# A change to a kernel

A Trainium2 kernel in Tile. Each change is traced through the code before it is run; then its result is given, and at the end why.

## The inputs

From the reference program:

~~~python
D_MODEL = 1024
BATCH = 1
SEQ = 1024
DEPTH = 1
DEC_BATCH = 8
DEC_SEQ = 1
PAST_LEN = 8192
PAGE_SIZE = 128
HEAD_DIM = 64
C_RWKV = 3 * D_MODEL // 8
C_HGRN = 3 * D_MODEL // 8
C_LRU = D_MODEL - C_RWKV - C_HGRN
D_MIX = C_RWKV + C_HGRN + C_LRU
RWKV_HEADS = C_RWKV // HEAD_DIM
HGRN_HEADS = C_HGRN // HEAD_DIM
HGRN_KDIM = 64
HGRN_FDIM = HGRN_HEADS * HGRN_KDIM
HGRN_CHUNK = 64
LRU_BLOCKS = 4
LRU_BLOCK = C_LRU // LRU_BLOCKS
CONV_WIDTH = 4
LRU_C = 8.0
W_LORA = 64
A_LORA = 64
G_LORA = 128
RWKV_COLS = 3 * C_RWKV + W_LORA + A_LORA + G_LORA
HGRN_COLS = 2 * HGRN_FDIM + 2 * C_HGRN
LRU_COLS = 2 * C_LRU
C_IN = RWKV_COLS + HGRN_COLS + LRU_COLS
D_FF = 4 * D_MODEL
NORM_EPS = 1e-6
GN_EPS = 64e-5
kernel_name = 'hybrid_rwkv7_hgrn2_rglru_decode_step'
F32 = jnp.float32
_first_inputs = setup_inputs
_narrow_inputs = setup_inputs
~~~

The reference program's inputs, by name, type and shape:

~~~text
x_prompt: float32 [1, 1024, 1024]
x_sample: float32 [8, 1, 1024]
state_wkv: float32 [1, 8, 6, 64, 64]
state_shift: float32 [1, 8, 1024]
state_hgrn: float32 [1, 8, 6, 64, 64]
state_lru: float32 [1, 8, 256]
state_conv: float32 [1, 8, 3, 256]
norm1_g: float32 [1, 1024]
w_in: float32 [1, 1024, 3456]
mu_shift: float32 [1, 1408]
rwkv_w0: float32 [1, 384]
rwkv_w_up: float32 [1, 64, 384]
rwkv_a0: float32 [1, 384]
rwkv_a_up: float32 [1, 64, 384]
rwkv_g_up: float32 [1, 128, 384]
rwkv_k_k: float32 [1, 384]
rwkv_k_a: float32 [1, 384]
rwkv_r_k: float32 [1, 6, 64]
rwkv_ln_w: float32 [1, 384]
rwkv_ln_b: float32 [1, 384]
hgrn_lb: float32 [1, 384]
hgrn_norm_g: float32 [1, 384]
lru_conv_w: float32 [1, 4, 256]
lru_conv_b: float32 [1, 256]
lru_wa: float32 [1, 4, 64, 64]
lru_ba: float32 [1, 256]
lru_wx: float32 [1, 4, 64, 64]
lru_bx: float32 [1, 256]
lru_lambda: float32 [1, 256]
w_out: float32 [1, 1024, 1024]
norm2_g: float32 [1, 1024]
mlp_w1: float32 [1, 1024, 4096]
mlp_w2: float32 [1, 4096, 1024]
final_g: float32 [1024]
~~~

## The kernel

This version passes the check below. Parts that the changes do not touch are left out, as marked.

~~~python
import math
from contextlib import ExitStack
import concourse.bass as bass
import concourse.tile as tile
from concourse import mybir
from concourse.masks import make_identity
from concourse._compat import with_exitstack
F32 = mybir.dt.float32
F32R = mybir.dt.float32r
I32 = mybir.dt.int32
AF = mybir.ActivationFunctionType
ALU = mybir.AluOpType
AX = mybir.AxisListType
PSUM = bass.MemoryType.PSUM
P = 128
D = 1024
KT = 8
T = 1024
NB = 8
TS = T + NB
TP = TS + NB
CH = ((0, 512), (512, 256), (768, 264))
HT = 512
HW = HT + NB
QT = 256
NQ = QT // 64
C = 64
NCK = HT // C
EPS = 1e-6
GN_EPS = 64e-5
DECAY = 0.5 * math.exp(-0.5)
FF = 4096
FB = 4
RPM, HPM = 6, 8
L_EV, L_OPS, D1, D2, D3, D4, D5, D6, D7, D8, D9, D10, D11, D12, D13, D14, D15, D16, D17, D18, D19, D20, D21, D22, D23, D24, D25, D26, D27, D28, D29, D30, D31, D32, D33, D34, D35, D36, D37, D38, D39, D40, D41, D42, L_N0, L_RB = 1.59, 2.88, 2, 10.6, 3.9, 1.6, 1.6, 1.6, 6.4, 1.6, 0.5, 1.6, 4.5, 2.08, 2.6, 1.6, 1.6, 1.4, 1.4, 3.04, 6, 1.6, 1.5, 3, 1.45, 2, 3, 0.8, 2, 2.6, 4, 4, 4, 1.6, 1.6, 6.31, 1.6, 3.3, 3, 0.99, 9.63, 1.6, 2.2, 1.1, 7.82, 0.54
N_WARM = 10
FIRST = tuple(f"in{col}_0" for col in (1152, 1280))
PRI = [-100, 0, 0, 300, 300, 300, 100, 300]
ORDER = [[(x[0], int(x[1])) for x in half.split()] for half in ("r0 w0 l0 h0 r1 l1 h1 r2 h2", "w0 r0 h0 r1 h1 l0 r2 h2 l1")]
NFB = FF // (FB * P)
COL_R, COL_K, COL_V, COL_WA, COL_G = 0, 384, 768, 1152, 1280
COL_HQ, COL_HF, COL_HI, COL_HG = 1408, 1792, 2176, 2560
COL_LX, COL_LG = 2944, 3200
@with_exitstack
def kernel_body(ctx: ExitStack, tc: tile.TileContext, i, o):
    nc = tc.nc
    V, S, G, PE = nc.vector, nc.scalar, nc.gpsimd, nc.tensor
    act = S.activation
    const = ctx.enter_context(tc.tile_pool(name="const", bufs=1))
    psum = ctx.enter_context(tc.tile_pool(name="psum", bufs=1, space=PSUM))
    wpool = ctx.enter_context(tc.tile_pool(name="wpool", bufs=2))
    PS_BUFS = {"big": 2, "ra": 2, "ch": 1, "o": 1, "h": 2}
    def ps(tag, name):
        return psum.tile([P, 512], F32, tag=tag, name=name, bufs=PS_BUFS[tag])
    now = [0.0]
    done = {}
    def mm(out, lhsT, rhs, start=True, stop=True):
        n, m = rhs.free_size(), lhsT.free_size()
        now[0] += n / 2400 if rhs.dtype == F32R else 0.19 if n < 16 else max(n, m) / (600 if m > 64 else 800)
        PE.matmul(out, lhsT, rhs, start=start, stop=stop)
    def tr(out, in_, idn):
        now[0] += 0.11
        PE.transpose(out, in_, idn)
    def ev(key, delay=1.5):
        done[key] = now[0] + delay
    def weave(streams, filler, to_the_end=False):
        live = [[g, 0.0, None, p] for g, p in zip(streams + [filler], PRI)]
        fill = live[-1]
        def ready(s):
            if s[2] is not None:
                if callable(s[2]):
                    if not s[2]():
                        return None
                    s[1], s[2] = now[0], None
                elif s[2] in done:
                    s[1], s[2] = max(s[1], done[s[2]]), None
                else:
                    return None
            return s[1]
        while live if to_the_end else len(live) > 1:
            r = [(ready(s), q, s) for q, s in enumerate(live)]
            r = [x for x in r if x[0] is not None]
            assert r, [s[2] for s in live]
            c = [x for x in r if x[2] is not fill and x[0] <= now[0]] or [x for x in r if x[2] is fill and x[0] <= now[0]]
            if not c:
                now[0] = min(x[0] for x in r)
                continue
            s = min(c)[2]
            try:
                with tc.high_priority(offset=s[3]):
                    w = next(s[0])
            except StopIteration:
                live.remove(s)
                continue
            if isinstance(w, (int, float)):
                s[1] = now[0] + w
            else:
                s[1], s[2] = now[0], w
    def bc(ap, shape):
        return ap.to_broadcast(shape)
    mhalf = const.tile([P, 32], F32, name="mhalf")
    G.memset(mhalf, -0.5)
    def rpow(ap):
        e = mhalf[0:ap.shape[0], 0:ap.free_size()]
        G.tensor_tensor(ap, ap, e if len(ap.shape) == 2 else e.rearrange("p (a b) -> p a b", b=ap.shape[2]), op=ALU.pow)
    mixp = ctx.enter_context(tc.tile_pool(name="mixp", bufs=1, side="right"))
    mix = [mixp.tile([P, TP], F32, name=f"mix{k}") for k in range(KT)]
    XC = ((0, HT), (HT, HT + 2 * NB))
    vt = const.tile([P, i["vecs"].shape[1]], F32, name="vt")
    nc.scalar.dma_start(vt, i["vecs"])
    def x_cols(k, hf):
        return mix[k][:, XC[hf][0]:XC[hf][0] + XC[hf][1]]
    def x_load(hf, ks=range(KT), place=lambda ins: ins):
        for k in ks:
            place(nc.sync.dma_start(x_cols(k, hf), i["xt"][k * P:(k + 1) * P, XC[hf][0]:XC[hf][0] + XC[hf][1]]))
    ident = const.tile([P, P], F32, name="ident")
    make_identity(nc, ident)
    bones = const.tile([P, P], F32, name="bones")
    G.memset(bones, 0.0)
    for h in range(2):
        G.memset(bones[h * 64:h * 64 + 64, h * 64:h * 64 + 64], 1.0)
    bones2 = bones.rearrange("p (h c) -> p h c", c=64)[:, :, 0]
    cmask = const.tile([P, 9, 64], F32, name="cmask")
    id64, smask, lmask = cmask[:, 0, :], cmask[:, 1:3, :], cmask[:, 3:9, :]
    rmask = const.tile([P, NQ, C], F32, name="rmask")
    G.memset(rmask, 1.0)
    G.memset(rmask[:, :, 0:1], 0.0)
    rmask_f = rmask.rearrange("p c t -> p (c t)")
    ones = const.tile([P, 1], F32, name="ones")
    V.memset(ones, 1.0)
    def lm(l, n):
        return bc(lmask[:, l, None, :].bitcast(I32), [P, n, 64])
    at = {}
    nrow = 0
    for name, n in zip((x for x, _ in VECS), (8, 11, 3, 3, 3, 3, 3, 3, 3, 3, 3, 8, 2, 2, 2, 2, 8)):
        at[name] = nrow
        nrow += n
    def vec(name, k, n=1):
        return vt[:, at[name] + k:at[name] + k + n]
    def derived(name, src, n, m, a):
        t = const.tile([P, n], F32, name=name)
        V.tensor_scalar(t, vec(src, 0, n), m, a, op0=ALU.mult, op1=ALU.add)
        return t
    omm = derived("omm", "mu", 11, -1.0, 1.0)
    hw0 = derived("hw0", "w0", 3, 0.5, 0.0)
    ha0 = derived("ha0", "a0", 3, 0.5, 0.0)
    hka = derived("hka", "ka", 3, 0.5, 0.0)
    omka = derived("omka", "ka", 3, -0.5, 1.0)
    hhg = derived("hhg", "hg", 3, 0.5, 0.0)
    hba = derived("hba", "ba", 2, 0.5, 0.0)
    hbx = derived("hbx", "bx", 2, 0.5, 0.0)
    lb = const.tile([P, 3], F32, name="lb")
    lb2 = const.tile([P, 3], F32, name="lb2")
    fA = const.tile([P, 3], F32, name="fA")
    fB = const.tile([P, 3], F32, name="fB")
    V.tensor_tensor(lb, vec("lb", 0, 3), vec("lb", 0, 3), op=ALU.subtract)
    act(lb, lb, AF.Exp)
    V.reciprocal(lb2, lb)
    V.tensor_tensor(lb, lb, lb2, op=ALU.mult)
    V.tensor_tensor(lb, lb, lb, op=ALU.subtract)
    V.tensor_scalar(fA, lb, -0.5, 0.5, op0=ALU.mult, op1=ALU.add)
    V.tensor_scalar(fB, lb, 0.5, 0.5, op0=ALU.mult, op1=ALU.add)
    nfA = const.tile([P, 3], F32, name="nfA")
    V.tensor_scalar(nfA, fA, -1.0, None, op0=ALU.mult)
    sp2 = const.tile([P, 2], F32, name="sp2")
    sp_e = const.tile([P, 2], F32, name="sp_e")
    sp_q = const.tile([P, 2], F32, name="sp_q")
    sp_s = const.tile([P, 2], F32, name="sp_s")
    V.tensor_scalar(sp_q, vec("lam", 0, 2), -1.0, None, op0=ALU.mult)
    V.tensor_tensor(sp_s, sp_q, vec("lam", 0, 2), op=ALU.max)
    act(sp_e, sp_s, AF.Exp, scale=-1.0)
    V.tensor_scalar(sp_s, sp_e, 2.0, None, op0=ALU.add)
    V.reciprocal(sp_s, sp_s)
    V.tensor_tensor(sp_e, sp_e, sp_s, op=ALU.mult)
    V.tensor_tensor(sp_s, sp_e, sp_e, op=ALU.mult)
    V.memset(sp2, 1.0 / 19.0)
    for n in range(17, 0, -2):
        V.tensor_tensor(sp2, sp2, sp_s, op=ALU.mult)
        V.tensor_scalar(sp2, sp2, 1.0 / n, None, op0=ALU.add)
    V.tensor_tensor(sp2, sp2, sp_e, op=ALU.mult)
    V.tensor_scalar(sp_q, sp_q, 0.0, 2.0, op0=ALU.max, op1=ALU.mult)
    V.scalar_tensor_tensor(sp2, sp2, 4.0, sp_q, op0=ALU.mult, op1=ALU.add)
    nsp2 = const.tile([P, 2], F32, name="nsp2")
    V.tensor_scalar(nsp2, sp2, -2.0, None, op0=ALU.mult)
    waup = const.tile([P, 384], F32, name="waup")
    gup = const.tile([P, 384], F32, name="gup")
    small = ctx.enter_context(tc.tile_pool(name="small", bufs=2))
    def inv_root(src, n, scale, eps, name):
        a = small.tile([P, 32], F32, tag="ir", name=f"ir_{name}", bufs=4)
        V.tensor_scalar(a[:, :n], src, scale, eps, op0=ALU.mult, op1=ALU.add)
        rpow(a[:, :n])
        return a
    def head_inv_root(sq, n, name, tag, floor, tmp):
        pc = ps(tag, f"pc_{name}")
        nt = n // P
        for t in range(nt):
            mm(pc[:, 2 * t:2 * t + 2], sq[:, t * P:(t + 1) * P], bones2)
        a = small.tile([P, 2 * nt], F32, tag="ir_kk", name=f"ir_{name}", bufs=1)
        V.tensor_scalar(a, pc[:, :2 * nt], floor, None, op0=ALU.max)
        rpow(a)
        V.tensor_copy(tmp.rearrange("p (x c) -> p x c", c=64), bc(a[:, :, None], [P, 2 * nt, 64]))
        yield D1
        pb = ps(tag, f"pb_{name}")
        for t in range(nt):
            tr(pb[:, t * P:(t + 1) * P], tmp[:, t * P:(t + 1) * P], ident)
        return pb[:, 0:n]
    def load_w(src, name, kt=KT, wpool=wpool, dst=None, parts=1):
        raw = wpool.tile([P, kt, P], F32, tag=f"raw{kt}", name=f"raw_{name}", bufs=2)
        wh, wl = dst or (wpool.tile([P, kt, P], F32R, tag=f"{q}{kt}", name=f"{q}_{name}", bufs=2) for q in ("wh", "wl"))
        for g in range(parts):
            ks = slice(g * kt // parts, (g + 1) * kt // parts)
            nc.sync.dma_start(raw[:, ks], src[:, ks])
            act(wh[:, ks], raw[:, ks], AF.Copy)
            if name in FIRST:
                V.tensor_tensor(wl[:, ks], raw[:, ks], wh[:, ks], op=ALU.subtract)
            else:
                act(wl[:, ks], wh[:, ks].bitcast(F32), AF.Copy, scale=-1.0)
                G.dma_start(wl[:, ks], src[:, ks], accum_op=ALU.add)
        return wh, wl
    def dense_steps(out, wh, wl, xh, xl, ks=range(KT), first=True, last=True):
        n = 0
        for k in ks:
            for a, b in ((wh, xh), (wh, xl), (wl, xh)):
                mm(out, a[:, k, :], b(k), start=first and n == 0, stop=last and n == 3 * len(ks) - 1)
                n += 1
                if n % 2 == 0:
                    yield 0.0
    def run(steps):
        for _ in steps:
            pass
    def dense(*args, **kw):
        run(dense_steps(*args, **kw))
    phase1 = ExitStack()
    xnp = ctx.enter_context(tc.tile_pool(name="xnp", bufs=1))
    rwp = phase1.enter_context(tc.tile_pool(name="rwp", bufs=1))
    phase0 = ExitStack()
    hgp = phase0.enter_context(tc.tile_pool(name="hgp", bufs=1, side="right"))
    xh, xl = [], []
    def warm(n):
        pt = ps("big", "warm")
        for _ in range(n):
            mm(pt[:, 0:P], ident, ident)
    def norm1(hf):
        n = HT + hf * NB
        pc = ps("h", f"xc{hf}")
        nt = 4 + hf
        a = small.tile([P, 8], F32, tag="ir_x", name=f"ir_x{hf}", bufs=1)
        G.memset(a, 1.0)
        for k in range(KT):
            x = x_cols(k, hf)[:, :n]
            tag = ("xc", "b", "att", "kh", "qe", "kt", "kq", "kq")[k] if hf == 0 else "kq" if k else "xc"
            sq = hgp.tile([P, HW if tag in ("xc", "kq") else HT], F32, tag=tag, name=f"xsq{hf}_{k}", bufs=2 if tag == "kq" else 1)[:, :n]
            if hf == 0 and k < 4:
                G.tensor_tensor(sq, x, x, op=ALU.mult)
            elif hf == 0:
# ... lines 256 to 263 left out
        for t in range(nt):
            w = min(P, n - t * P)
            mm(pc[0:w, t:t + 1], acc[:, t * P:t * P + w], ones)
        V.tensor_scalar(a[:, 0:4], pc[:, 0:4], 1.0 / D, EPS, op0=ALU.mult, op1=ALU.add)
# ... lines 268 to 272 left out
        for t in range(nt):
            w = min(P, n - t * P)
            mm(rbs[t // 4][:, t % 4 * P:t % 4 * P + w], bc(a[0:w, t:t + 1], [w, P]), ident[0:w, 0:w])
        if hf == 0:
# ... lines 277 to 279 left out
        rs = hgp.tile([P, HW], F32, tag="kq", name="xrb", bufs=2)
# ... lines 281 to 286 left out
    def xn_cols(hf):
        n = XC[hf][1]
        xh[:] = [xnp.tile([P, HT + 16], F32R, tag=f"xh{k}", name=f"xh{k}") for k in range(KT)]
        xl[:] = [xnp.tile([P, HT + 16], F32R, tag=f"xl{k}", name=f"xl{k}") for k in range(KT)]
        for k in range(KT):
            g = vec("g1", k) if hf == 0 else 1.0
            act(xh[k][:, :n], x_cols(k, hf), AF.Identity, scale=g)
            V.scalar_tensor_tensor(xl[k][:, :n], x_cols(k, hf), g, xh[k][:, :n].bitcast(F32), op0=ALU.mult, op1=ALU.subtract)
    def shift_out():
        sh = small.tile([P, KT, 1 + NB], F32, tag="sh", name="sh", bufs=1)
        for k in range(KT):
            G.tensor_copy(sh[:, k, :], mix[k][:, T - 1:TS])
        nc.gpsimd.dma_start(o["shift"], sh)
    HCH = (((0, 512),), ((0, 256), (256, 264)))
    free = {"pm": RPM, "hpm": HPM}
    def take(tag):
        yield lambda: free[tag] > 0
        free[tag] -= 1
    ahead = []
    def ask_w():
        if ahead:
            nxt = ahead[0]()
            ahead[0] = lambda: nxt
    def next_w(ask=True):
        w = ahead.pop(0)()
        if ask:
            ask_w()
        return w
    rb0 = mix[dict(r=0, h=3, l=6)[ORDER[0][-1][0]] + ORDER[0][-1][1]][:, 0:HT]
    early = {}
    def project(hf, col, c0, n, bank="big"):
        pt = ps(bank, f"in{col}_{hf}_{c0}")
        yield from dense_steps(pt[:, :n], *ws_[0], lambda k: xh[k][:, c0:c0 + n], lambda k: xl[k][:, c0:c0 + n])
        return pt[:, :n]
    def take_out(hf, out, pt):
        if hf == 0:
            V.tensor_tensor(out, pt, rb0, op=ALU.mult)
        else:
            S.copy(out, pt)
    ws_ = [None]
    def in_proj(hf, col, evac, shift=False):
        if (hf, col) not in early:
            ws_[0] = next_w()
        for c0, n in HCH[hf]:
            if shift and c0 + n == HW:
                n += NB
            pt = early.pop((hf, col), None)
            if pt is None:
                pt = yield from project(hf, col, c0, n)
            if hf == 0 and ("rb",) not in done:
                yield ("rb",)
            evac(pt, c0, n)
    bnd = const.tile([P, 11], F32, name="bnd")
    def shifted(hf, col, name, out, tag, bufs):
        k = col // P
        pr = rwp.tile([P, HT + 16], F32, tag="praw", name=f"praw_{name}", bufs=1)
        pm = rwp.tile([P, HW], F32, tag=tag, name=f"pm_{name}", bufs=bufs)
        def evac(pt, c0, n):
            take_out(hf, pr[:, c0:c0 + n], pt)
        yield from in_proj(hf, col, evac, shift=True)
# ... lines 347 to 357 left out
    sm = {nm: hgp.tile([P, 3, NB], F32, name=f"sm_{nm}") for nm in "rkv"}
    def rw_lora(_, hf):
        n = HT if hf == 0 else HW
        x = []
        yield from shifted(hf, COL_WA, f"wa{hf}", x, "xwa", 2)
        act(x[0][0:64, :n], x[0][0:64, :n], AF.Tanh)
        yield from shifted(hf, COL_G, f"xg{hf}", x, "xg", 2)
        act(x[1][:, :n], x[1][:, :n], AF.Tanh, scale=0.5)
        G.tensor_scalar(x[1][:, :n], x[1][:, :n], 0.5, 0.5, op0=ALU.mult, op1=ALU.add)
        lora[hf] = x
        ev(("lora", hf), 3.0)
    def rw_proj(j, hf):
        x = []
        for nm, col in (("r", COL_R), ("k", COL_K), ("v", COL_V)):
            yield from take("pm")
            yield from shifted(hf, col + j * P, f"{nm}{j}_{hf}", x, "pm", RPM)
            if hf == 1:
                G.tensor_copy(sm[nm][:, j, :], x[-1][:, HT:HW])
        rkv[j, hf] = x
        ev(("rkv", j, hf), 4.0)
    rw_state = [None, None, None]
    rw_st = [[rwp.tile([P, P], F32, name=f"st{j}_{q}") for q in range(2)] for j in range(3)]
# ... lines 380 to 384 left out
    PARTS = [(j, hf, qt) for hf in range(2) for j in range(3) for qt in range(2)]
    live = {}
    def w2(tag, n, bufs=2, name=None):
        return rwp.tile([P, QT], F32, tag=tag, name=f"{name or tag}_{n}", bufs=bufs)
    def units():
        for h in range(2):
            for c in range(NQ):
                yield c, h, brow[c % 2], slice(((c // 2) * 2 + h) * C, ((c // 2) * 2 + h) * C + C)
    def rw_operands(q):
        j, hf, qt = PARTS[q]
        n = f"{j}_{hf}_{qt}"
        q0 = qt * QT
# ... lines 397 to 402 left out
        def ck(ap):
            return ap.rearrange("p (c t) -> p c t", t=C)
# ... lines 405 to 424 left out
        ee = rwp.tile([P, NQ, C + 1], F32, tag="ee", name=f"ee_{n}", bufs=3)
        ar = rwp.tile([P, NQ, 2, C], F32, tag="ar", name=f"ar_{n}", bufs=3)
        kb = rwp.tile([P, NQ // 2, 4, C], F32, tag="kb", name=f"kb_{n}", bufs=1)
        kbt = rwp.tile([P, NQ, P], F32, tag="kbt", name=f"kbt_{n}", bufs=3)
        uv = rwp.tile([P, NQ, P], F32, tag="uv", name=f"uv_{n}", bufs=3)
# ... lines 430 to 464 left out
        live[q] = dict(ee=ee, ar=ar, kb=kb, kbt=kbt, uv=uv, bo=bo)
        ev(("A2", q), L_EV)
        yield D9
    def rw_inverse(q):
        j, hf, qt = PARTS[q]
        n = f"{j}_{hf}_{qt}"
        yield ("A2", q)
        ar, kb, uv = (live[q][x] for x in ("ar", "kb", "uv"))
        sc = rwp.tile([P, 2 * NQ, P], F32, tag="sc", name=f"sc_{n}", bufs=3)
# ... lines 474 to 477 left out
            pt = ps("ra", f"sc{h}_{n}")
# ... lines 479 to 495 left out
        for l in range(1, 6):
            last = l == 5
            wm = w2("wm", n, 2, f"wm{l}")
            wm3 = wm.rearrange("p (u t) -> p u t", t=C)
            pt = ps("ra", f"W{l}_{n}")[:, 0:QT]
            pt3 = pt.rearrange("p (u t) -> p u t", t=C)
            for c, h, b, cc in units():
                if last:
                    u, b0 = cc.start // C, b.start
                    mm(pt3[b0 + 32:b0 + 64, u, 0:32], sc[b0:b0 + 32, 2 * c + h, 32:64], xm[b0:b0 + 32, u, 0:32])
                else:
                    mm(pt[b, cc], sc[b, 2 * c + h, 0:64], xmf[b, cc])
            if last:
                for b0 in (0, 64):
                    S.copy(wm3[b0 + 32:b0 + 64, :, 0:32], pt3[b0 + 32:b0 + 64, :, 0:32])
# ... lines 511 to 513 left out
            pt = ps("ra", f"Y{l}_{n}")[:, 0:QT]
            pt3 = pt.rearrange("p (u t) -> p u t", t=C)
            for c, h, b, cc in units():
                if last:
                    u, b0 = cc.start // C, b.start
                    mm(pt3[b0:b0 + 32, u, 32:64], wm3[b0 + 32:b0 + 64, u, 0:32], ym[b0 + 32:b0 + 64, u, 32:64])
                else:
                    mm(pt[b, cc], wm[b, cc], ymf[b, cc])
            if last:
                for b0 in (0, 64):
                    V.tensor_copy(ym[b0:b0 + 32, :, 32:64], pt3[b0:b0 + 32, :, 32:64])
# ... lines 525 to 533 left out
        pt = ps("ra", f"mv_{n}")[:, 0:QT]
# ... lines 535 to 537 left out
        live[q].update(sc=sc, ym=ym, xm=xm)
        ev(("B", q), L_EV)
        yield D15
    def rw_chain(q):
        j, hf, qt = PARTS[q]
        n = f"{j}_{hf}_{qt}"
        yield ("B", q)
# ... lines 545 to 547 left out
        for c in range(NQ):
            st = rw_state[j]
            b = brow[c % 2]
            first = st is None
            mv = xm[b, (c // 2) * 2:(c // 2) * 2 + 2, :].rearrange("p h v -> p (h v)")
            if first:
                rh = mv
            else:
                mm(pt[b, 0:P], ar[:, c, 0, :], st)
                rht = rwp.tile([P, P], F32, tag="rh", name=f"rh{c}_{n}", bufs=1)
# ... lines 558 to 568 left out
            out = po[krow[c % 2], (c // 2) * P:(c // 2) * P + P]
            if not first:
                mm(out, ar[:, c, 1, :], st, stop=False)
            for h in range(2):
                hp = slice(h * 64, h * 64 + 64)
                mm(out[:, hp], sc[:, 2 * c + h, 64:128], uv[:, c, hp], start=first, stop=first or h == 1)
            wc = ee[:, c, C:C + 1]
            sn = rw_st[j][c % 2]
            if not first:
                ws = rwp.tile([P, P], F32, tag="ws", name=f"ws{c}_{n}", bufs=2)
# ... lines 579 to 586 left out
            if c == NQ - 1:
# ... lines 588 to 590 left out
                sums = small.tile([P, 2, NQ], F32, tag="gs", name=f"gs_{n}", bufs=2)
# ... lines 592 to 595 left out
            yield D18
        if hf == 1 and qt == 1:
            nc.gpsimd.dma_start(o["p_wkv"][j], rw_state[j])
    def rw_finish(q):
        j, hf, qt = PARTS[q]
        n = f"{j}_{hf}_{qt}"
        yield ("C", q)
# ... lines 603 to 605 left out
        sq = small.tile([P, 64], F32, tag="gsq", name=f"gsq_{n}", bufs=1)
# ... lines 607 to 626 left out
    def rw_sample_lora():
        tcol = slice(HT, HW)
        xwa, sg = lora[1]
        out = hgp.tile([P, 3, 3, NB], F32, name="s_lora")
        for q, (w, x) in enumerate(((waup[0:64], xwa[0:64]), (waup[64:128], xwa[64:128]), (gup, sg))):
            pl = ps("h", f"s_lora{q}")
            for j in range(3):
                mm(pl[:, j * NB:(j + 1) * NB], w[:, j * P:(j + 1) * P], x[:, tcol])
            V.tensor_copy(out[:, q], pl[:, 0:24].rearrange("p (j b) -> p j b", b=NB))
        return out
    def rw_sample(j, lora):
        yield ("rkv", j, 1)
        def t1(name):
            return hgp.tile([P, NB], F32, tag=f"s_{name}", name=f"s_{name}{j}")
        def sv(name):
            return vec(name, j)
        B3 = [P, NB, 64]
        st = hgp.tile(B3, F32, tag="kh", name=f"s_st{j}", bufs=1)
        tm = hgp.tile(B3, F32, tag="qe", name=f"s_tm{j}", bufs=1)
        dg = hgp.tile(B3, F32, tag="kt", name=f"s_dg{j}", bufs=1)
# ... lines 647 to 669 left out
        def cols(x):
            return bc(x[:, :, None], B3)
        def sums(x, name):
            pd = ps("h", f"rows_{name}{j}")
            mm(pd, bones, x.rearrange("p b v -> p (b v)"))
            return pd.rearrange("p (b v) -> p b v", v=64)
# ... lines 676 to 709 left out
    def hp_tile(name):
        return hgp.tile([P, HW + 3], F32, tag="hpm", name=name, bufs=HPM)
# ... lines 712 to 718 left out
                def evac_f(pt, c0, n):
                    x = t[:, c0:c0 + n]
                    if hf == 0:
                        take_out(hf, x, pt)
                    act(x, pt if hf else x, AF.Tanh, scale=0.5)
                yield from in_proj(hf, COL_HF + j * P, evac_f)
            elif w == "g":
                def evac_g(pt, c0, n):
                    if hf == 0:
                        take_out(hf, pt, pt)
                    act(t[:, c0:c0 + n], pt, AF.Tanh, scale=0.5)
                    V.scalar_tensor_tensor(t[:, c0:c0 + n], t[:, c0:c0 + n], 1.0, pt, op0=ALU.add, op1=ALU.mult)
# ... lines 731 to 737 left out
    rqs = [hgp.tile([P, 2, HT // 2], F32, name=f"rq{q}") for q in range(2)]
# ... lines 739 to 741 left out
    def hg_run(j, hf):
        yield ("hg", j, hf)
        th, q, iv, gs = hgin[j, hf]
        lf = hgp.tile([P, HW], F32, tag="kq", name=f"lf{j}_{hf}", bufs=2)[:, 0:HT]
        A, B = fA[:, j:j + 1], fB[:, j:j + 1]
# ... lines 747 to 749 left out
        if hf == 1:
            fs = small.tile([P, NB], F32, tag="hfs", name=f"hfs{j}")
# ... lines 752 to 759 left out
    def hg_finish(j, om, x, gsv):
        V.scalar_tensor_tensor(om, x, hhg[:, j:j + 1], gsv, op0=ALU.mult, op1=ALU.mult)
    def hg_half(j, hf, lf, kin, q, iv, gs):
# ... lines 763 to 766 left out
        b = pool.tile([P, NCK, C], F32, tag="b", name=f"b_{n}", bufs=1)
# ... lines 768 to 770 left out
        att = pool.tile([P, 2, NCK // 2, C], F32, tag="att", name=f"att_{n}", bufs=1)
        A4 = [P, 2, NCK // 2, C]
        def scaled(l):
            hh = 1 << l
            kq = pool.tile([P, HW], F32, tag="kq", name=f"kq{l}_{n}", bufs=2)[:, 0:HT]
# ... lines 776 to 790 left out
        def gram(l, kq, rq):
            hh = 1 << l
            pt = ps("h", f"gram{l}_{n}")[:, 0:4 * C]
            pt4 = pt.rearrange("p (h c t) -> p h c t", h=2, t=C // 2)
            for c in range(NCK):
                op_ = slice((c % 2) * 64, (c % 2) * 64 + 64)
                mm(pt4[op_, :, c // 2, :], kq[:, c * C:(c + 1) * C], rq[:, :, c * C // 2:(c + 1) * C // 2])
            V.copy_predicated(att.rearrange("p h c (m r j) -> p (h c) m r j", r=2, j=hh)[:, :, :, 1, :],
                              bc(lmask[:, l, :].rearrange("p (m r j) -> p m r j", r=2, j=hh)[:, None, :, 1, :].bitcast(I32),
                                 [P, NCK, C // (2 * hh), hh]),
                              pt.rearrange("p (x m j) -> p x m j", x=NCK, j=hh))
        vt_ = pool.tile([P, 4, P], F32, tag="vt", name=f"vt_{n}", bufs=1)
# ... lines 803 to 806 left out
        qk = pool.tile([P, HT], F32, tag="kh", name=f"qk_{n}", bufs=1)
# ... lines 808 to 822 left out
        wl_ = pool.tile([P, NCK], F32, tag="wl", name=f"wl_{n}", bufs=1)
        act(wl_, b[:, :, C - 1], AF.Exp)
        kh = pool.tile([P, NCK, C], F32, tag="kh", name=f"kh_{n}", bufs=1)
# ... lines 826 to 829 left out
        qe = pool.tile([P, NCK, C], F32, tag="qe", name=f"qe_{n}", bufs=1)
# ... lines 831 to 839 left out
        kt = pool.tile([P, 4, P], F32, tag="kt", name=f"kt_{n}", bufs=1)
# ... lines 841 to 850 left out
        ad = pool.tile([P, 2, 4 * C], F32, tag="kh", name=f"ad_{n}", bufs=1)
# ... lines 852 to 854 left out
        for c in range(NCK):
            st = hg_state[j]
            pc = ad[:, c % 2, (c // 2) * C:(c // 2 + 1) * C]
            sn = pool.tile([P, C], F32, tag="hst", name=f"hst{c}_{n}", bufs=10)
            if st is None:
                V.tensor_copy(sn, pc)
            else:
# ... lines 862 to 866 left out
        for c in range(NCK):
            pp = slice((c % 2) * 64, (c % 2) * 64 + 64)
            for h in range(2):
                out = po[pp, (c // 2) * P + h * 64:(c // 2) * P + h * 64 + 64]
                mm(out, att[pp, h, c // 2, :], vt_[pp, c // 2, h * 64:h * 64 + 64], start=c < 2 and h == 0, stop=c > 5 and h == 1 and sts[c] is None)
        for c in range(NCK):
            pp = slice((c % 2) * 64, (c % 2) * 64 + 64)
            for h in range(2):
                out = po[pp, (c // 2) * P + h * 64:(c // 2) * P + h * 64 + 64]
                if sts[c] is not None:
                    mm(out, qp[c // 4][:, h, c % 4 * C:c % 4 * C + C], sts[c], start=False, stop=c > 5 and h == 1)
        sums = small.tile([P, NCK], F32, tag="hs", name=f"hs_{n}", bufs=2)
        ot = pool.tile([P, HT], F32, tag="qe", name=f"hot_{n}", bufs=1)
# ... lines 880 to 887 left out
        for c in range(4):
            tr(pt[:, c * P:(c + 1) * P], ot[:, c * P:(c + 1) * P], ident)
        hg_finish(j, mix[3 + j][:, cs], pt, gs[:, 0:HT])
        yield D35
    def hg_sample(j, fs, kin, q, iv, gs):
        pool = hgp
        B3 = [P, NB, 64]
        st = pool.tile(B3, F32, tag="kh", name=f"hsst{j}", bufs=1)
        nc.gpsimd.dma_start(st, i["hgrn"][j])
        dg = pool.tile(B3, F32, tag="kt", name=f"hsdg{j}", bufs=1)
        G.tensor_tensor(dg, bc(id64[:, None, :], B3), bc(iv[:, :, None], B3), op=ALU.mult)
        G.tensor_tensor(st, st, bc(fs[:, :, None], B3), op=ALU.mult)
        yield D36
        pd = ps("h", f"hsrow{j}")
        mm(pd, bones, dg.rearrange("p b k -> p (b k)"))
        V.tensor_tensor(dg, pd.rearrange("p (b k) -> p b k", k=64), bc(kin[:, :, None], B3), op=ALU.mult)
        G.tensor_tensor(st, st, dg, op=ALU.add)
        nc.gpsimd.dma_start(o["s_hgrn"][j], st)
        yield D37
        po = ps("h", f"hso{j}")
        for b in range(NB):
            for h in range(2):
                hp = slice(h * 64, h * 64 + 64)
                mm(po[hp, b:b + 1], st[hp, b, :], q[hp, b:b + 1])
        om = mix[3 + j][:, T:TS]
        V.tensor_copy(om, po[:, 0:NB])
        sq = small.tile([P, NB], F32, tag="hssq", name=f"hssq{j}")
        V.tensor_tensor(sq, om, om, op=ALU.mult)
        yield D38
        pq = ps("h", f"hsq{j}")
        mm(pq[:, 0:NB], bones, sq)
        ir = inv_root(pq[:, 0:NB], NB, 1.0 / 64.0, EPS, f"hs{j}")
        V.tensor_tensor(om, om, ir[:, 0:NB], op=ALU.mult)
        hg_finish(j, om, om, gs)
    lcar = const.tile([P, 2, 4], F32, name="lcar")
    G.memset(lcar, 0.0)
    def lru_proj(t, hf):
        if hf == 1:
            yield ("LRU", t, 0)
        x = []
        for w in ("xb", "gl", "gq"):
            yield from take("hpm")
            x.append(hp_tile(f"l{w}{t}_{hf}"))
        xb, gl, gq = x
        G.tensor_copy(xb[:, 0:3], lcar[:, t, 0:3])
        yield from in_proj(hf, COL_LX + t * P, lambda pt, c0, n: take_out(hf, xb[:, 3 + c0:3 + c0 + n], pt))
        def evac_g(pt, c0, n):
            take_out(hf, gl[:, c0:c0 + n], pt)
            act(gq[:, c0:c0 + n], gl[:, c0:c0 + n], AF.Square)
        yield from in_proj(hf, COL_LG + t * P, evac_g)
        lruin[t, hf] = x
        ev(("lru", t, hf), 1.5)
    def lru(t, hf):
        yield ("lru", t, hf)
        xb, gl, gq = lruin[t, hf]
        n = HT if hf == 0 else HW
        s0 = hf * HT
        def f(ap):
            return ap[:, 0:n]
        V.tensor_scalar(f(gq), f(gq), 0.044715, 1.0, op0=ALU.mult, op1=ALU.add)
        V.tensor_tensor(f(gq), f(gq), f(gl), op=ALU.mult)
        act(f(gq), f(gq), AF.Tanh, scale=math.sqrt(2.0 / math.pi))
        V.scalar_tensor_tensor(f(gl), f(gq), 1.0, f(gl), op0=ALU.add, op1=ALU.mult)
        def cw(j):
            return vec("cw", 2 * j + t)
        xc = hgp.tile([P, HW], F32, tag="xc", name=f"lxc{t}_{hf}", bufs=1)
        V.tensor_scalar(f(xc), xb[:, 3:3 + n], cw(3), vec("cb", t), op0=ALU.mult, op1=ALU.add)
        cv = cst[:, t, 0:24].rearrange("p (b j) -> p b j", j=3)
        for j in range(3):
            V.scalar_tensor_tensor(xc[:, 0:HT], xb[:, j:j + HT], cw(j), xc[:, 0:HT], op0=ALU.mult, op1=ALU.add)
            if hf == 1:
                V.scalar_tensor_tensor(xc[:, HT:HW], cv[:, :, j], cw(j), xc[:, HT:HW], op0=ALU.mult, op1=ALU.add)
        if hf == 0:
            V.tensor_copy(lcar[:, t, 0:3], xb[:, HT:HT + 3])
        else:
            so = small.tile([P, 36], F32, tag="lso", name=f"lso{t}", bufs=1)
            V.tensor_copy(so[:, 9:12], xb[:, HT:HT + 3])
            sv = so[:, 12:36].rearrange("p (b j) -> p b j", j=3)
            V.tensor_copy(sv[:, :, 0:2], cv[:, :, 1:3])
            V.tensor_copy(sv[:, :, 2], xb[:, 3 + HT:3 + HW])
        rt, it = xb, gq
        yield D39
        for g, (dst, bias) in enumerate(((rt, hba), (it, hbx))):
            for c0, w in (((0, 512),) if hf == 0 else ((0, 260), (260, 260))):
                pt = ps("o", f"lg{t}_{g}_{hf}_{c0}")
                mm(pt[:, 0:w], lruw[:, 2 * g + t, :], xc[:, c0:c0 + w])
                act(dst[:, c0:c0 + w], pt[:, 0:w], AF.Tanh, bias=bias[:, t:t + 1], scale=0.5)
                yield D40
        V.scalar_tensor_tensor(f(xc), f(it), 1.0, f(xc), op0=ALU.add, op1=ALU.mult)
        m = gq
        act(f(m), f(rt), AF.Exp, bias=nsp2[:, t:t + 1], scale=nsp2[:, t:t + 1])
        act(f(rt), f(rt), AF.Tanh, bias=sp2[:, t:t + 1], scale=sp2[:, t:t + 1])
        V.scalar_tensor_tensor(f(m), f(m), 1.0, f(rt), op0=ALU.add, op1=ALU.mult)
        V.tensor_scalar(f(rt), f(m), -1.0, 1.0, op0=ALU.mult, op1=ALU.add)
        V.scalar_tensor_tensor(f(m), f(rt), 1.0, f(m), op0=ALU.add, op1=ALU.mult)
        V.tensor_scalar(f(m), f(m), 1e-12, None, op0=ALU.max)
        act(f(m), f(m), AF.Sqrt)
        V.scalar_tensor_tensor(f(m), f(m), 0.5, f(xc), op0=ALU.mult, op1=ALU.mult)
        hs = xc
        V.tensor_tensor_scan(hs[:, 0:HT], rt[:, 0:HT], m[:, 0:HT], 0.0 if hf == 0 else lcar[:, t, 3:4], op0=ALU.mult, op1=ALU.add)
        if hf == 1:
            V.tensor_tensor(hs[:, HT:HW], rt[:, HT:HW], cst[:, t, 24:32], op=ALU.mult)
            V.tensor_tensor(hs[:, HT:HW], hs[:, HT:HW], m[:, HT:HW], op=ALU.add)
        V.scalar_tensor_tensor(mix[6 + t][:, s0:s0 + n], f(gl), 0.5, f(hs), op0=ALU.mult, op1=ALU.mult)
        free["hpm"] += 3
        ev(("LRU", t, hf), 14.0)
        if hf == 0:
            V.tensor_copy(lcar[:, t, 3:4], hs[:, HT - 1:HT])
            return
        V.tensor_copy(so[:, 0:9], hs[:, HT - 1:HW])
        nc.gpsimd.dma_start(o["lru"][t], so)
    x2 = mix
    OCH = (CH[0:1], CH[1:3])
    acc = {}
    KS = (0, 1, 3, 4, 6, 7, 2, 5)
    def mixed(k, hf):
        if k < 3:
            return [("P", 6 * hf + 2 * k + 1)] + [("HG", k, 1)] * hf
        return [("HG", k - 3, hf) if k < 6 else ("LRU", k - 6, hf)]
    def out_proj(hf):
        s0, n = hf * HT, HT if hf == 0 else HW
        mh = [xnp.tile([P, HT + 16], F32R, tag=f"xh{k}", name=f"mh{k}") for k in range(KT)]
        ml = [xnp.tile([P, HT + 16], F32R, tag=f"xl{k}", name=f"ml{k}") for k in range(KT)]
        def split(ks):
            for k in ks:
                for key in mixed(k, hf):
                    yield key
                act(mh[k][:, :n], mix[k][:, s0:s0 + n], AF.Copy)
                V.tensor_tensor(ml[k][:, :n], mix[k][:, s0:s0 + n], mh[k][:, :n].bitcast(F32), op=ALU.subtract)
        def evac(m, c0, cn, pt, xt):
            xm = x2[m][:, c0:c0 + cn]
            V.tensor_tensor(xm, pt[:, :cn], xt, op=ALU.add)
            a = acc[c0][:, :cn]
            if m == 0:
                act(a, xm, AF.Square)
            else:
                sq = rwp.tile([P, HW], F32, tag="pm", name=f"sq{m}_{c0}", bufs=RPM)
                act(sq[:, :cn], xm, AF.Square)
                V.tensor_tensor(a, a, sq[:, :cn], op=ALU.add)
            if m == KT - 1:
                ev(("acc", c0), 2.5)
        def load(m):
            ws[m] = next_w(m + 1 < lead or m >= lead)
            xts[m] = rwp.tile([P, HW], F32, tag="pm", name=f"xr{m}_{hf}", bufs=RPM)
            nc.gpsimd.dma_start(xts[m][:, :n], i["xt"][m * P:(m + 1) * P, s0:s0 + n])
        yield from split(KS[:6])
        lead = 1 + hf
        ws, pts = {}, {}
        def part(m, ks):
            for c0, cn in OCH[hf]:
                if ks[0] == KS[0]:
                    pts[m, c0] = ps("ra" if m == 1 and lead == 2 else "big", f"out{m}_{c0}")
                lc = slice(c0 - s0, c0 - s0 + cn)
                yield from dense_steps(pts[m, c0][:, :cn], *ws[m], lambda k: mh[k][:, lc], lambda k: ml[k][:, lc], ks,
                                       first=ks[0] == KS[0], last=ks[-1] == KS[-1])
                if ks[-1] == KS[-1]:
                    evac(m, c0, cn, pts[m, c0], xts[m][:, lc])
        xts = {}
        for m in range(lead):
            load(m)
            yield from part(m, KS[:6])
        yield from split(KS[6:])
        if hf == 1:
            yield ("end",)
        for m in range(KT):
            if m >= lead:
                load(m)
            yield from part(m, KS[6:] if m < lead else KS)
            if m < lead:
                ask_w()
    def norm2(c0, n, tmp):
        yield ("acc", c0)
        pc = ps("ch", f"nc_{c0}")
        nt = (n + P - 1) // P
        a = small.tile([P, 8], F32, tag="ir_n", name=f"ir_n{c0}", bufs=3)
        G.memset(a, 1.0)
        for t in range(nt):
            w = min(P, n - t * P)
            mm(pc[0:w, t:t + 1], acc[c0][:, t * P:t * P + w], ones)
        V.tensor_scalar(a[:, 0:n // P], pc[:, 0:n // P], 1.0 / D, EPS, op0=ALU.mult, op1=ALU.add)
        if n % P:
            V.tensor_scalar(a[0:n % P, nt - 1:nt], pc[0:n % P, nt - 1:nt], 1.0 / D, EPS, op0=ALU.mult, op1=ALU.add)
        rpow(a[:, 0:nt])
        yield D41
        rb = ps("h" if c0 == 768 else "o", f"nb_{c0}")
        for t0 in range(0, n, P):
            w = min(P, n - t0)
            mm(rb[:, t0:t0 + w], bc(a[0:w, t0 // P:t0 // P + 1], [w, P]), ident[0:w, 0:w])
        for k in range(KT):
            tt = tmp(f"tt{k}_{c0}")
            h, l = nhl(k, c0, n)
            V.scalar_tensor_tensor(tt[:, :n], x2[k][:, c0:c0 + n], vec("g2", k), rb[:, :n], op0=ALU.mult, op1=ALU.mult)
            act(h, tt[:, :n], AF.Copy)
            E = V if k % 2 else G
            E.tensor_tensor(l, tt[:, :n], h.bitcast(F32), op=ALU.subtract)
            yield D42
        ev(("nh", c0), 3.0)
    lruw = const.tile([P, 4, P], F32, name="lruw")
    G.memset(lruw, 0.0)
    cst = const.tile([P, 2, 32], F32, name="lcst")
    def cols(group, j):
        return [c + j * P for c in dict(w=(COL_WA, COL_G), r=(COL_R, COL_K, COL_V), h=(COL_HF, COL_HQ, COL_HI, COL_HG),
                                        l=(COL_LX, COL_LG))[group]]
    def projections():
        for col, bank in zip((col for group, j in ORDER[0] for col in cols(group, j)), ("big", "big", "o")):
            ws_[0] = next_w()
            early[0, col] = yield from project(0, col, 0, HT, bank)
        for hf in range(2):
            for group, j in ORDER[hf]:
                yield from dict(w=rw_lora, r=rw_proj, h=hg_proj, l=lru_proj)[group](j, hf)
                if (group, hf) == ("w", 0):
                    x_load(1, place=tc.keep_in_program_order)
                    ev(("x", 1), 8.0)
                    for dst, name in ((cmask, "masks"), (waup, "waup"), (gup, "gup"), (cst, "lcst")):
                        nc.sync.dma_start(dst, i[name])
                    for h in range(2):
                        nc.sync.dma_start(lruw[h * 64:h * 64 + 64, :, h * 64:h * 64 + 64], i["lruw"][h])
            if hf == 0:
                xn_cols(1)
                shift_out()
        acc[0] = rwp.tile([P, HT + 16], F32, tag="praw", name="acc0", bufs=1)
        yield from out_proj(0)
        yield from middle()
    def each(f, *args):
        for a in args:
            yield from f(*a)
    def hgrn():
        yield from norm1(0)
        yield ("x", 1)
        yield from norm1(1)
        for hf in range(2):
            if hf == 1:
                yield ("lora", 1)
                s_lora = rw_sample_lora()
            for j in range(3):
                if hf == 1:
                    yield from rw_sample(j, s_lora)
                yield from hg_run(j, hf)
    NP = [(q,) for q in range(len(PARTS))]
    def start():
        ahead.extend((lambda col=col, hf=hf: load_w(i["w_in"][col // P], f"in{col}_{hf}", parts=2 if not hf and col == COL_WA else 1))
                     for hf in range(2) for group, j in ORDER[hf] for col in cols(group, j))
        ahead.extend((lambda m=m, hf=hf: load_w(i["w_out"][m], f"out{m}_{hf}")) for hf in range(2) for m in range(KT))
        ahead.extend((lambda f=f: load_w(i["w1"][f], f"w1_{f}")) for f in range(2))
        with tc.high_priority(offset=2000):
            ask_w()
            x_load(0)
            xn_cols(0)
        warm(N_WARM)
    later = []
    def nhl(k, c0, n):
        if c0 == 0:
            return nh0[k], nl0[k]
        if not later:
            later.extend([xnp.tile([P, HT + 16], F32R, tag=f"{t}{q}", name=f"n{t}{q}") for q in range(KT)] for t in ("xh", "xl"))
        return (later[q][k][:, c0 - HT:c0 - HT + n] for q in range(2))
    mlps = []
    def middle():
        yield from out_proj(1)
        phase1.close()
        mlps.append(ctx.enter_context(tc.tile_pool(name="mlp", bufs=1, reuse_waits="tile")))
        mlp = mlps[0]
        mlps.append(mlp.tile([P, D], F32, name="fg"))
        nc.gpsimd.dma_start(mlps[1], i["final_g"].partition_broadcast(P))
        us = [up_tile(*next_w()) for f in range(2)]
        for c in CH:
            for f in range(2):
                yield ("nh", c[0])
                yield from up_chunk(f, us[f], *c)
        mlps.append(us)
    def up_tile(wh, wl):
        return [mlps[0].tile([P, TS], F32R, tag=t, name=t, bufs=5) for t in ("hh", "hl")] + [wh, wl]
    def up_chunk(f, u, c0, n):
        hh, hl, wh, wl = u
        pt = ps("big", f"up{f}_{c0}")
        yield from dense_steps(pt[:, :n], wh, wl, lambda k: nhl_(k, c0, n)[0], lambda k: nhl_(k, c0, n)[1])
        rl = mlps[0].tile([P, 512], F32, tag="rl", name=f"rl{f}_{c0}", bufs=2)
        act(rl[:, :n], pt[:, :n], AF.Relu)
        V.scalar_tensor_tensor(rl[:, :n], pt[:, :n], 0.0, rl[:, :n], op0=ALU.max, op1=ALU.mult)
        act(hh[:, c0:c0 + n], rl[:, :n], AF.Copy)
        V.tensor_tensor(hl[:, c0:c0 + n], rl[:, :n], hh[:, c0:c0 + n].bitcast(F32), op=ALU.subtract)
    def nhl_(k, c0, n):
        return tuple(nhl(k, c0, n))
    def norms():
        yield from norm2(*CH[0], lambda nm: rwp.tile([P, HW], F32, tag="pm", name=nm, bufs=RPM))
        for c in CH[1:]:
            yield from norm2(*c, lambda nm: mlps[0].tile([P, 512], F32, tag="wl4", name=nm, bufs=2))
    with tc.manual_schedule(engines={mybir.EngineType.PE}):
        start()
        dense_work = projections()
        weave([each(rw_chain, *NP), each(rw_inverse, *NP[0::2]), each(rw_inverse, *NP[1::2]), each(rw_operands, *NP), each(rw_finish, *NP), hgrn(),
               each(lru, *((t, hf) for hf in range(2) for t in range(2)))], dense_work)
        done["end",] = now[0]
        phase0.close()
        nhp = ctx.enter_context(tc.tile_pool(name="nhp", bufs=1, side="right", reuse_waits="tile"))
        nh0, nl0 = ([nhp.tile([P, HT], F32R, name=f"{q}0_{k}") for k in range(KT)] for q in ("nh", "nl"))
        for c0, n in CH[1:]:
            acc[c0] = nhp.tile([P, 264], F32, name=f"acc{c0}")
        weave([norms()], dense_work, to_the_end=True)
    mlp, fg, first = mlps
    def whole(f):
        u = up_tile(*load_w(i["w1"][f], f"w1_{f}"))
        for c in CH:
            run(up_chunk(f, u, *c))
        return u[:2]
    def final_banks(t):
        if t == 8:
            return [ps("ch", f"fin{t}_0"), ps("o", f"fin{t}_1")]
        return [ps("ra" if t % 2 else "h", f"fin{t}_{g}") for g in range(2)]
    def final_rows(t, m, pts):
        n = P if t < 8 else NB
        tr(pts[m // 4][0:n, m % 4 * P:(m % 4 + 1) * P], x2[m][:, t * P:t * P + n], ident)
    def final_tiles(t):
        ss = small.tile([P, 2], F32, tag="fss", name=f"fss{t}", bufs=3)
        if t == 8:
            return ss, [mlp.tile([P, 512], F32, tag="rl", name=f"yt{t}", bufs=2) for g in range(2)]
        yt = mlp.tile([P, D], F32, tag="yt", name=f"yt{t}", bufs=2)
        return ss, [yt[:, g * 512:(g + 1) * 512] for g in range(2)]
    def final_squares(t, g, pts, ss, yt):
        n = P if t < 8 else NB
        act(yt[g][0:n], pts[g][0:n, :], AF.Square, scale=1.0 / 32.0, accum_out=ss[0:n, g:g + 1])
    def final(t, pts, ss, yt):
# ... lines 1210 to 1213 left out
        for g in range(2):
            gc = slice(g * 512, (g + 1) * 512)
            if t in (7, 8) and g == 1:
                act(yt[g][0:n], pts[g][0:n, :], AF.Identity, scale=ss[0:n, 0:1])
                G.tensor_tensor(yt[g][0:n], yt[g][0:n], fg[0:n, gc], op=ALU.mult)
# ... lines 1219 to 1221 left out
    def down(b, m, wh, wl, cols):
        for c0, n in cols:
            pt = ps("big", f"dn{b}_{m}_{c0}")
            dense(pt[:, :n], wh, wl, lambda k: hid[k][0][:, c0:c0 + n], lambda k: hid[k][1][:, c0:c0 + n], range(FB))
            V.tensor_tensor(x2[m][:, c0:c0 + n], x2[m][:, c0:c0 + n], pt[:, :n], op=ALU.add)
    def w_down(b, m):
        return i["w2"][b, m]
# ... lines 1229 to 1236 left out
    for m in range(KT):
        if m < 6:
            w = wpool.tile([P, 2, FB, P], F32R, tag=("raw8", "wh8", "wl8")[m % 3], name=f"w2_{m}", bufs=2)
# ... lines 1240 to 1242 left out
    for c0, n in CH:
        tiles = range(c0 // P, (c0 + n + P - 1) // P)
        beside = len(tiles) < 4
        fin = {t: (final_banks(t), *final_tiles(t)) for t in tiles} if beside else {}
        for m in range(KT):
# ... lines 1248 to 1252 left out
        for t in tiles:
            if not beside:
                fin[t] = (final_banks(t), *final_tiles(t))
                for m in range(KT):
# ... lines 1257 to 1260 left out
VECS = (("g1", "norm1_g"), ("mu", "mu_shift"), ("w0", "rwkv_w0"), ("a0", "rwkv_a0"), ("kk", "rwkv_k_k"), ("ka", "rwkv_k_a"),
        ("rk", "rwkv_r_k"), ("lnw", "rwkv_ln_w"), ("lnb", "rwkv_ln_b"), ("lb", "hgrn_lb"), ("hg", "hgrn_norm_g"),
        ("cw", "lru_conv_w"), ("cb", "lru_conv_b"), ("ba", "lru_ba"), ("bx", "lru_bx"), ("lam", "lru_lambda"), ("g2", "norm2_g"))
_OUTS = [("y_prompt", (T, D)), ("y_sample", (NB, D)), ("shift", (P, KT, 1 + NB)), ("p_wkv", (3, P, P)), ("p_hgrn", (3, P, 64)),
         ("lru", (2, P, 36)), ("s_wkv", (3, P, NB, 64)), ("s_hgrn", (3, P, NB, 64))]
def column_tiles(np, w, rows):
    r, c = w.shape
    return w.reshape(r // rows, rows // P, P, c // P, P).transpose(0, 3, 2, 1, 4)
def lay_out(np, a):
    def heads(x):
        return x.reshape(NB, 3, 2, 64, 64).transpose(1, 2, 3, 0, 4).reshape(3, P, NB, 64)
# ... lines 1272 to 1286 left out
def outputs(np, r):
    def heads(x):
        return x.reshape(3, 2, 64, NB, 64).transpose(3, 0, 1, 2, 4).reshape(1, NB, 6, 64, 64)
    sh = r["shift"].transpose(2, 1, 0).reshape(1 + NB, D)
    wkv = r["p_wkv"].reshape(3, 2, 64, 2, 64)
    wkv = np.stack([wkv[:, h, :, h] for h in range(2)], axis=1).reshape(1, 1, 6, 64, 64)
    lru = r["lru"].reshape(256, 36)
    out = (r["y_prompt"][None], r["y_sample"][:, None], wkv.swapaxes(3, 4), sh[None, None, 0], r["p_hgrn"].reshape(1, 1, 6, 64, 64),
           lru[:, 0][None, None], lru[:, 9:12].T[None, None], heads(r["s_wkv"]).swapaxes(3, 4), sh[None, 1:], heads(r["s_hgrn"]),
           lru[:, 1:9].T[None], lru[:, 12:].reshape(256, NB, 3).transpose(1, 2, 0)[None])
    return tuple(np.ascontiguousarray(x) for x in out)
def build(arrays):
    import concourse.bacc as bacc
    nc = bacc.Bacc("TRN2", target_bir_lowering=False, num_devices=1, dynamic_dma_scratch_size=2048)
    i = {n: nc.dram_tensor(f"in_{n}", x.shape, mybir.dt.from_np(x.dtype), kind="ExternalInput").ap() for n, x in arrays.items()}
    o = {n: nc.dram_tensor(f"out_{n}", shape, F32, kind="ExternalOutput").ap() for n, shape in _OUTS}
    with tile.TileContext(nc, schedule_with_timeline_sim=True) as tc:
        kernel_body(tc, i, o)
    return nc
def kernel(**inputs):
    import numpy as np
    from concourse.bass_utils import run_bass_kernel_spmd
    arrays = {n: np.ascontiguousarray(x) for n, x in lay_out(np, {n: np.asarray(x) for n, x in inputs.items()}).items()}
    nc = build(arrays)
    r = run_bass_kernel_spmd(nc, [{f"in_{n}": x for n, x in arrays.items()}], core_ids=[0]).results[0]
    return outputs(np, {n: r[f"out_{n}"] for n, _ in _OUTS})
~~~

## The check

Each version is built for the chip and then run in the instruction-level simulator with its race detector on. The run must end, and the outputs must be finite and agree with the reference within bounds. A version can fail by a data race, a semaphore race, a deadlock, NaN or inf, wrong values, a read of memory that it has not written, or a refusal by the build. The simulator fills memory that was never written with NaN and refuses most reads of bytes that still belong to an earlier tile. Tile gives a tile its slot at its first write; tiles of one tag take their slots in the order in which the code first writes them, while other ready work may be reordered; a deadlock over slots is found when the kernel is built.

## Change 1, to the kernel above

~~~diff
--- before.py
+++ after.py
@@ -34,6 +34,7 @@
 RPM, HPM = 6, 8
 L_EV, L_OPS, D1, D2, D3, D4, D5, D6, D7, D8, D9, D10, D11, D12, D13, D14, D15, D16, D17, D18, D19, D20, D21, D22, D23, D24, D25, D26, D27, D28, D29, D30, D31, D32, D33, D34, D35, D36, D37, D38, D39, D40, D41, D42, L_N0, L_RB = 1.59, 2.88, 2, 10.6, 3.9, 1.6, 1.6, 1.6, 6.4, 1.6, 0.5, 1.6, 4.5, 2.08, 2.6, 1.6, 1.6, 1.4, 1.4, 3.04, 6, 1.6, 1.5, 3, 1.45, 2, 3, 0.8, 2, 2.6, 4, 4, 4, 1.6, 1.6, 6.31, 1.6, 3.3, 3, 0.99, 9.63, 1.6, 2.2, 1.1, 7.82, 0.54
 N_WARM = 10
+HOLD = 1.2
 FIRST = tuple(f"in{col}_0" for col in (1152, 1280))
 PRI = [-100, 0, 0, 300, 300, 300, 100, 300]
 ORDER = [[(x[0], int(x[1])) for x in half.split()] for half in ("r0 w0 l0 h0 r1 l1 h1 r2 h2", "w0 r0 h0 r1 h1 l0 r2 h2 l1")]
@@ -66,6 +67,7 @@
     def weave(streams, filler, to_the_end=False):
         live = [[g, 0.0, None, p] for g, p in zip(streams + [filler], PRI)]
         fill = live[-1]
+        last = fill
         def ready(s):
             if s[2] is not None:
                 if callable(s[2]):
@@ -85,7 +87,9 @@
             if not c:
                 now[0] = min(x[0] for x in r)
                 continue
-            s = min(c)[2]
+            if last is fill and len(c) == 1 and c[0][2] is not fill and now[0] - c[0][0] < HOLD:
+                c = [x for x in r if x[2] is fill and x[0] <= now[0]] or c
+            s = last = min(c)[2]
             try:
                 with tc.high_priority(offset=s[3]):
                     w = next(s[0])
~~~

### Trace

1. The diff, hunk by hunk.
- Hunk 1 adds the constant `HOLD = 1.2`, in the units of `now[0]`.
- Hunk 2 adds `last = fill` in `weave`, a Python variable only.
- Hunk 3 replaces `s = min(c)[2]` with a rule: if the filler ran last, exactly one non-filler stream is ready, and it has been ready for under 1.2, the filler steps instead. No tile, shape, tag or index changes. The trace order of instructions changes, and PE runs under `tc.manual_schedule`, so PE order and the order of first writes per tag change.

2. Can the new rule crash the Python or stall the weave? `c[0]` is `(ready, q, s)`; `min(c)` has unique `q`, so generators are never compared. If the filler is not ready, `or c` keeps the stream. If the filler is ready it steps: `dense_steps` issues two `mm` and yields 0.0. With F32R and n = 512, each step adds 2 × 512/2400 = 0.427. A stream ready at time t is held at t, t+0.427 and t+0.853, then runs at t+1.28. At n = 264 each step adds 0.22, so six steps. Filler steps that add no time end at a `take` or key yield, after which the filler is either unready or advances. The hold is bounded.

3. End of the first weave: `while len(live) > 1`. The filler stops at `yield ("end",)` in `out_proj(1)`; `done["end",]` is set only after the weave, so it cannot pass that point or finish early. In the second weave (`to_the_end=True`), after the filler raises StopIteration `last is fill` can still hold, but the filler list is empty and `or c` applies. Both loops terminate.

4. Can the filler read something before its writer is traced? Its gates are keys and counters: `("rb",)`, `take`, `("LRU", t, 0)`, `mixed(k, hf)`, `("end",)`, `("nh", c0)`. `ready` returns None until the key is in `done`, so holding a stream holds its `ev` too, and the filler blocks. In `in_proj`, `("rb",) not in done` skips the yield only once `ev` was called; where norm1 calls it is in lines left out.

5. Ungated orderings that rest on timing.
- `xn_cols(1)` reads `x_cols(k, 1)`, which `norm1(1)` in `hgrn` also handles; with `g = 1.0` for hf 1 the normalisation must precede it, and no key is printed there. The filler reaches `xn_cols(1)` only after h0, h1 and h2 of half 0: 12 HGRN tiles plus 6 LRU tiles, 18 in all against `HPM = 8`. So `take("hpm")` needs releases from `hg_run`, and `hgrn` calls `hg_run` only after `norm1(1)` has finished. LRU gives back only 6, and 8 + 6 = 14 < 18 if hg_proj takes four each; hg_proj is left out.
- `middle` passes `phase1.close()` with no key while `norm2(CH[0])` takes `rwp` tiles. `acc[0]` was signalled at the end of `out_proj(0)`, so norm2 is ready at the start of weave two. Its course: D41 = 2.2 plus eight D42 = 1.1, about 11, plus at most about 1.3 per step of hold, roughly 24 in all. The filler's remaining work: m = 0, 1 with two k each, 6 × 520/2400 × 2 = 2.6, and m = 2..7 at 24 × 520/2400 = 5.2 each, 31.2; about 34. Norm2(0) ends before the close.
- `norm2(CH[1])` uses `mlps[0]`: `ev(("acc", 512), 2.5)` comes at m = 7, then chunk 768 takes 24 × 264/2400 = 2.64. The hold delays norm2 further, and `tmp` is reached only after D41, by when `mlps` is filled.

6. Slots. Tags shared between filler and streams include PSUM "o" (early projection, lru and others), "ra" (`out1_*` with lead 2), "pm" in `load` and `evac` without `take`. `out_proj(1)` holds "ra" tiles across `split(KS[6:])`, which waits on `("P", 11)`. Could rw_inverse still need "ra" then? `part(1, KS[:6])` follows `split(KS[:6])`, which needs `("P", 9)`, HG 1 and LRU keys; those gates are logical. Whether inverse 11 has finished its "ra" use by then is a matter of timing: the filler first spends m = 0, 3.9, and inverse runs well ahead of finish 9. Holds delay streams only while the filler is ready, and before this point it is blocked on keys. The printed lines give no cycle. The early "o" bank is consumed on `("rb",)` before lru can start, because lru waits on `("lru", t, hf)`.

7. Accumulation groups: extra filler matmuls between stream matmuls go to "big" banks, separate tiles. Stream steps stay atomic between yields, and with separate tiles no new `start=True` lands in another group's bank. Tile generates semaphores from the traced order.

8. Left out: hg_proj, hg_run, norm1 and rw_* hold further gates and releases.

9. Forecast: the change moves streams back by at most about 1.3 per step, behind the filler. The riskiest point is `phase1.close()` against `norm2(CH[0])`, closed by the 24 against 34 margin; next is the "ra" slot use, gated by `mixed`. A pass is expected, with a slot deadlock as the residual risk.

Verdict before the run: it passes the check (chance of passing: 80 in 100).

### Result

The version deadlocked.

~~~text
DeadlockException: Deadlock detected!
Tile wh_out2_1_8855 (needed by I-8858, InstActivation from kernel.py::217) is waiting for a slot of tag 'wh8' of pool 'wpool' (bufs=2); all of that tag's slots are held by wh_out0_1_8258, wh_out1_1_8366.
Tile raw_out4_1_8961 (needed by I-8964, InstDMACopy from kernel.py::216) is waiting for a slot of tag 'raw8' of pool 'wpool' (bufs=2); all of that tag's slots are held by raw_out2_1_8854, raw_out3_1_8881.
Tile Y2_2_1_1_8558 (needed by I-8559, InstMatmult from kernel.py::61) is waiting for a slot of tag 'ra' of pool 'psum' (bufs=2); all of that tag's slots are held by out1_512_8497, out1_768_8530.
If the tiles on a line above must be live at the same time, raise bufs= for their tag or give some of them another tag.
  line 1314, in kernel: nc = build(arrays)
  line 1307, in build: with tile.TileContext(nc, schedule_with_timeline_sim=True) as tc:
~~~

## Trying a fix

The third line of the message is the cycle. `out1_512` and `out1_768` hold both "ra" banks. `out_proj(1)` opens them in `part(1, KS[:6])` and finishes them only after `split(KS[6:])`, which waits for `("P", 11)`. `Y2_2_1_1` belongs to part 11 at `l == 2` of `rw_inverse`, so P 11 needs it; in the fixed PE order it stands behind the banks' first writes and ahead of their last matmuls. The `wh8` and `raw8` lines follow from those unfinished matmuls. `KS[:6]` needs only P 7 and P 9; step 6 saw the hold but trusted timing, and the HOLD rule lets the filler overtake. `out1_*` must come after inverse 11, whose end `("B", 11)` signals. Gating there keeps the hold and the bank plan; out0 uses "big", and `out_proj(0)` has lead 1.

~~~diff
--- before.py
+++ after.py
@@ -1050,4 +1050,6 @@
         for m in range(lead):
             load(m)
+            if m == 1:
+                yield ("B", 11)
             yield from part(m, KS[:6])
         yield from split(KS[6:])
~~~

The filler now opens `out1_512` and `out1_768` only after the last "ra" tile of `rw_inverse` has been traced. Inverse 11 needs no output of `out_proj(1)`, so the gate adds no cycle by the printed lines, and no tile or byte is added. `m == 1` occurs in that loop only with lead 2. The risks left are a further "ra" user in a left-out line of chain or finish, and another timing-only order that the hold moves, such as `phase1.close()` against `norm2`. Chance of passing: 85 in 100.

The patched version passed the check.

The pass confirms the reported cycle is cured. The gate keeps m = 1's matmuls from being traced before the end of inverse 11; the hold stays, and by the printed lines `lead = 1`, which was not run, would also avoid it. The patched version was not run on a chip. "`KS[:6]` needs only P 7 and P 9" is false: `mixed` also yields HG and LRU keys. "only after the last "ra" tile of `rw_inverse`" does not hold for inverse 10: no printed key orders inverse 10, in the other stream. For inverse 10, and for any "ra" user in the left-out lines, the order still rests on the modelled timing or on lines not shown.

## Why change 1 failed

The deciding rule comes from the message: a tile waits while all slots of its tag are held, and these holders depend on the waiter. None of the keys in `split(KS[:6])` covers inverse 11. In the printed lines of the kernel before the change only the modelled timing protected this, and `HOLD` lets the filler advance past a ready stream.

On a chip. The build stops while the instructions are being ordered, so no program exists and nothing reaches a chip.

The trace in hindsight. Step 6 asked the right question, "Could rw_inverse still need "ra" then?", and closed it on an assumption: "inverse runs well ahead of finish 9". Finish 9 bounds inverse 9, not inverse 11, and the message shows inverse 11 only at level 2 of 5.

"before this point it is blocked on keys" is false. `part(0, KS[:6])`, 18 × 520/2400 = 3.9, is ready filler work just before the "ra" allocation, where the hold applies.

"The printed lines give no cycle" is also false: `"ra": 2`, the two chunks of `OCH[1]`, `mixed(2, 1)` and `ps("ra", f"Y{l}_{n}")` form one as soon as the filler gets there first, and before the repair no printed key ruled that order out.

Step 9 called the "ra" use "gated by `mixed`", but the `mixed` key that covers part 11, `("P", 11)`, is waited on only after the slots are taken. It ranked `phase1.close()` higher; the patched version leaves that line alone and passes. Step 7 said the extra filler matmuls go to "big" banks; those of m = 1 in `part(m, KS[:6])` of `out_proj(1)` go to "ra".

To carry over. When a change alters only the interleaving of traced streams, list each tag whose slots one stream fills and holds across a wait on another stream. Check that a key or the order of the code, not a time estimate, puts first every allocation of the tag on which that wait depends, in whatever stream it is made.
